# A change to a kernel

A Trainium2 kernel in raw Bass. Each change is traced through the code before it is run; then its result is given, and at the end why.

## The inputs

From the reference program:

~~~python
D_MODEL = 1024
BATCH = 1
SEQ = 1024
DEPTH = 1
D_MIX = 2 * D_MODEL
D_CONV = D_MIX // 2
D_LRU = D_MIX - D_CONV
CONV_GROUPS = 8
LRU_HEADS = 8
LRU_HEAD_DIM = D_LRU // LRU_HEADS
CONV_KERNEL = 31
SHORT_CONV = 4
LRU_C = 8.0
D_IN = 3 * D_CONV + 2 * D_LRU
EPS = 1e-6
GRID_W = 64
CTX_LEN = 256
N_MIXERS = 2
M_HEADS = 4
M_DV = D_MODEL // M_HEADS
M_DK = M_DV // 2
M_CHUNK = 128
M_PROJ = 2 * M_HEADS * M_DK + 2 * M_HEADS * M_DV + 4 * M_HEADS
F_GROUPS = 8
F_GROUP_DIM = D_MODEL // F_GROUPS
FFN_DIM = 2816
CONV_W = 3
_drawn_inputs = setup_inputs
def setup_inputs(seed=0):
    out = dict(first_inputs(seed))
    for name, value in second_inputs(seed + 1).items():
        if name != "x":
            out[name + "_2"] = value
    return out
def setup_inputs(seed=0):
    import zlib
    import numpy as np
    out = dict(_drawn_inputs(seed))
    spreads = {}
    factors = {'dw_b': 3.961,
     'cln_b': 6.651,
     'pw2_b': 3.675,
     'br': 8.0,
     'bi': 5.924,
     'ffn_conv_b_2': 7.823}
    for name, (base, spread) in spreads.items():
        noise = np.random.default_rng([zlib.crc32(name.encode()), seed]).standard_normal(out[name].shape)
        drawn = base * np.exp(spread * noise) if base else spread * noise
        out[name] = __import__('jax').numpy.asarray(drawn.astype(out[name].dtype))
    for name, factor in factors.items():
        out[name] = (out[name] * factor).astype(out[name].dtype)
    return out
~~~

## The kernel

This version passes the check below. Parts that the changes do not touch are left out, as marked.

~~~python
from contextlib import ExitStack
import concourse.bass as bass
from concourse import mybir
F32 = mybir.dt.float32
F32R = mybir.dt.float32r
ALU = mybir.AluOpType
ACT = mybir.ActivationFunctionType
ds = bass.ds
P = 128
EPS = 1e-6
BIG = 1e30
GRID = 64
def block_pair_kernel(nc, A, out):
    x, ctx = A["x"][0], A["ctx_2"][0]
    SEQ, D = x.shape
    CTX = ctx.shape[0]
    KD = D // P
    NT = SEQ // P
    NC = CTX // P
# ... lines 20 to 23 left out
    HEADS, DK, DV = 4, P, D // 4
    ALL = CTX + SEQ
    NCH = ALL // P
    HQ = HEADS * DK
    MP = A["m_in_w_2"].shape[2]
    GATE_ROW = MP - 4 * HEADS
# ... lines 30 to 32 left out
    VW = DV + 1
# ... lines 34 to 42 left out
    qkvo_d = dram("qkvo_d", [NCH, P, GATE_ROW // P, P])
# ... lines 44 to 76 left out
    with ExitStack() as ctxs:
# ... lines 78 to 93 left out
        for a, b, n in (("xsh", "w_ok", KD), ("xsl", "va_ok", KD), ("i_ok", "kw_ok", KD), ("r_ok", "t_ps", KD), ("th_ok", "e_ok", KD),
                        ("m2", "q2_ok", KD), ("mult_ok", "d_ok", KD), ("lx_sb", "s_ps", KD), ("ls_sb", "den_ps", KD), ("a_ok", "num_ps", KD),
# ... lines 96 to 112 left out
        def ev(name):
            name = shared.get(name, (name, 0))[0]
            if name not in sems:
                sems[name] = sem(name)
            return sems[name]
        BEGIN_AT_ONE = ("cs_free0", "cs_free1", "res_free0", "res_free1", "msum_ok", "xs_ok",
                        "lru_y", "v_ok", "cs_out", "proj_out0", "proj_out1", "h_out0", "h_out1",
                        "ffn_conv", "ffn_silu", "act_sb",
                        "cs_sb", "p_ok", "num_free", "act_out", "bx", "h_sb0", "h_sb1")
        def at(name, n):
            return ev(name), n + (1 if name in BEGIN_AT_ONE else shared.get(name, (name, 0))[1])
        with nc.sbuf_tensor("mod_tiles", [P, 2 * KD, SEQ], F32) as mod_t:
# ... lines 125 to 127 left out
        with nc.sbuf_tensor("ctx_memory", [P, 4 * SEQ], F32) as ctx_mem:
# ... lines 129 to 135 left out
        with nc.sbuf_tensor("combined_tokens", [P, 4, KD // 2, SEQ // 2], F32R) as CT:
# ... lines 137 to 163 left out
        rec_t = [sb(f"rec{d}", [P, HEADS]) for d in range(2)]
        PSA = ctxs.enter_context(nc.psum_tensor("PS", [P, 4 * SEQ], F32))
        PS = [PSA[:, SEQ * b:SEQ * (b + 1)] for b in range(4)]
# ... lines 167 to 196 left out
        ctx_t = SCR[:, VP + LP + 3 * SEQ:].rearrange("p (c d) -> p c d", c=NC)
# ... lines 198 to 205 left out
        H = [strips(mod_t[:, 0:KD, :], n) for n in range(4)] + [halves(ctx_mem[:, SEQ * n:SEQ * (n + 1)]) for n in range(4)]
        H_GATE = [strips(mod_t[:, KD:2 * KD, :], n) for n in range(4)] + [strips(B1, n) for n in range(4)]
        H_PS = (1, 0, 1, 2, 3, 2, 3, 2)
        def head(n, h):
            return H[n][:, h // 2, DV * (h % 2):DV * (h % 2 + 1)]
# ... lines 211 to 242 left out
        def bank_read(q):
            s, i = divmod(q, 7)
# ... lines 245 to 255 left out
        M = []
        for d, flat in enumerate((b1, b2)):
# ... lines 258 to 263 left out
            loaded = [("q", HQ, HEADS), ("k", HQ, HEADS), ("U", HQ, HEADS), ("M", HQ, HEADS), ("va", HEADS * VW, HEADS)]
# ... lines 265 to 267 left out
            for slot, (buf, off) in enumerate(((SCR, d * n_loaded), (flat, second_slot))):
                take(buf, off, *loaded)
                m["slots"].append({name: m[name] for name, _, _ in loaded} | {
                    "qk": buf[:, off:off + 2 * HQ].rearrange("p (k n) -> p k n", n=P),
# ... lines 272 to 277 left out
            assert take(flat, tail, ("kw", HQ, HEADS), ("p", HQ, HEADS)) <= KD * SEQ
            M.append(m)
        NCOL = 3 * 2 * HEADS
        COLS = b1[:, M[0]["cols"]:M[0]["cols"] + NCH * NCOL].rearrange("p (c n) -> p c n", n=NCOL)
        ECOL = b2[:, M[1]["cols"]:M[1]["cols"] + NCH * 4 * HEADS].rearrange("p (c n) -> p c n", n=4 * HEADS)
        ROWS = ctx_mem[0:NCOL, 0:ALL]
        def chunk_of(n, d):
            if isinstance(n, int):
                return n if d == 0 else (NC - 1 - n if n < NC else NC + NCH - 1 - n)
            return n if d == 0 else n * -1 + (NC + NCH - 1)
        def gate_col(cols, q, n, d):
            return cols[:, ds(chunk_of(n, d), 1), (2 * q + d) * HEADS:(2 * q + d + 1) * HEADS].rearrange("p a h -> p (a h)")
# ... lines 290 to 308 left out
            return 2 * j + 1
        def lx_unit(i):
            return 2 * KD + 3 * i
        def ls_unit(i):
            return 2 * KD + 3 * i + (1 if i < KD - 1 else 2)
        def cs_unit(i):
            return 2 * KD + 3 * i + (2 if i < KD - 1 else 1)
        G1 = Product(KD)
        G2, G3 = Product(KD), Product(KD)
        CX = Product(HQ // P, tiles=HQ // P + 1)
        Q_TILES, QK_TILES = HQ // P, 2 * HQ // P
        V_PASSES = [(blocks, half) for blocks in (range(0, NCH // 2), range(NCH // 2, NCH)) for half in range(2)]
        V_STEP = KD // 4
        V_UNITS = 4 * len(V_PASSES)
        V_BLOCKS = NCH // 2
        GxG, Gx = Product(1), Product(QK_TILES + V_UNITS + KD, tiles=QK_TILES + KD)
        O_UNIT = 1 + QK_TILES + V_UNITS
        PAIR = GxG.T % 2
        STORES = [(1 + QK_TILES + KD - n + 1) // 2 for n in range(2)]
        v_bias = T[2]
        v_stage = [b1[:, 2 * ALL + LATE * D + HALF * n:2 * ALL + LATE * D + HALF * (n + 1)] for n in range(3)]
        def proj_index(e):
            return e if e <= QK_TILES else e + V_UNITS
        def v_bank(n):
            b = (4 + n) % 8
            return part(PS[b // 2], b % 2)
        def v_weights(t):
            return t[:].rearrange("p k n -> p (k n)").rearrange("p (k n) -> p k n", k=V_STEP)
        def num_bank(h):
            return part(PS[2 + h // 2], h % 2)[:, 0:VW]
        DEN = PSA[:, 2 * SEQ:4 * SEQ].rearrange("p (h c) -> p h c", c=HALF)[:, :, DV:VW].rearrange("p h o -> p (h o)")
        G5 = Product(2 * KD)
        KT_BANK = G5.T % 2
# ... lines 342 to 347 stand in the diff
        down = [(k, min(KD, KF - k)) for k in range(0, KF, KD)]
        G7 = [Product(KD * (1 + (k + kc == KF))) for k, kc in down]
        LAST, LAST_KC, OUT_T = len(down) - 1, down[-1][1], (T[2], T[4])
        OUT_BANK = [3, 2, 3, G7[LAST].T % 2]
        Y_BANK = [3, G7[LAST].T % 2] * 2
        X_BANK = [(G7[LAST].T + 1) % 2, 2] * 2
        LATE_T = (T[1], T[5], T[6], T[0])
        IN_PSUM = {name: n + 1 for n, name in enumerate(("o0", "o1", "o2", "x0", "o3", "y0", "x1", "y1", "x2", "x3", "y2", "y3"))}
        IN_SBUF = {name: n + 1 for n, name in enumerate(("o0", "o1", "o2", "x0", "o3", "x1", "x2", "x3"))}
        def squared(t):
            return t + 1 if t < KD else 2 * t + 1 - KD
        LAST_UNIT = Product.unit
        def cols_of(w, k0, kc, c):
            return w[k0 * P:(k0 + kc) * P, :].rearrange("(k p) n -> p k n", p=P)[:, :, ds(c, P)]
        class Chain:
            def __init__(self, eng, name):
                self.eng, self.sem, self.base, self.i, self.n, self.k = eng, ev(name), 0, 0, 0, 0
            def loop(self, i, n):
                self.base, self.i, self.n, self.k = self.base + self.k, i, n, 0
            def done(self, times):
                assert self.k == self.n, (self.k, self.n)
                self.base, self.i, self.n, self.k = self.base + self.n * times, 0, 0, 0
            def sig(self, ins):
                self.k += 1
                ins.then_inc(self.sem, 1)
            def wait(self, back=0):
                self.eng.wait_ge(self.sem, self.i * self.n + (self.base + self.k - back))
            def link(self, ins):
                self.sig(ins)
                self.wait()
        def bc(a, n):
            return a.rearrange("p (h o) -> p h o", o=1).to_broadcast([a.shape[0], a.shape[1], n])
        def recurrence(eng, prepare, heads, readout=None):
            def pair(k, at4, seq, seq_next, more=True):
# ... lines 382 to 384 left out
                heads(k, at4 // 2, at4 % 2, seq)
            assert NC == 2 and NT % 2 == 0
# ... lines 387 to 395 left out
        def place_of(j, d):
            return ORDER.index(j if d == 0 else NT - 1 - j)
        def indices(k, slot, d):
            n, x = 2 * k + slot, 4 * k + (2 * slot + d)
            return n, x, n + -NC, x + -2 * NC
        block = ctxs.enter_context(nc.Block())
        @block.sync
        def _(sp):
# ... lines 404 to 424 left out
            def ada_load(n):
                if n >= 3:
                    sp.wait_ge(*at("ada_summed", early_sums(n - 2)))
                h, k = divmod(n, KD)
                w, c = (mod_w, 2 * D) if h == 0 else (ada_w, D * (h - 1))
                sp.dma_start(ada_t[n % 3], w[P * k:P * (k + 1), c:c + D]).then_inc(ev(f"ada_in{n % 3}"), 16)
            for t in range(2 * KD):
                k, c = t % KD, (D, 0)[t // KD]
                sp.dma_start(mod_t[:, t, :], mod_w[P * k:P * (k + 1), c:c + D]).then_inc(ev(f"mod_in{t // 2}"), 16)
# ... lines 434 to 493 left out
            def proj_unit(t, s):
                if QK_TILES < t < O_UNIT:
                    (_, half), u = V_PASSES[(t - QK_TILES - 1) // 4], (t - QK_TILES - 1) % 4
# ... lines 497 to 500 left out
                col0 = MP - P if t == 0 else (t - 1) * P if t <= QK_TILES else 2 * HQ + D + (t - O_UNIT) * P
                unit(GxG.U + t, (GxG.U + s) % 2, cols_of(m_in_w, 0, KD, col0))
            def proj_store(e, s):
                sp.wait_ge(*at("proj_sb", e + 1))
                row = e - 1 if e <= QK_TILES else e - 1 + KD
                dst, src = (gates_d, stage[s][P - 4 * HEADS:P, :]) if e == 0 else \
                    (qkvo_d[NC:NCH, :, row, :].rearrange("c p t -> p c t"), stage[s][:, CTX:ALL].rearrange("p (c t) -> p c t", t=P))
# ... lines 508 to 519 left out
            for c in range(NC):
                sp.dma_start(qkvo_d[c, :, Q_TILES:2 * Q_TILES, :], kctx[:, :, P * c:P * (c + 1)]).then_inc(ev("kctx_out"), 16)
# ... lines 522 to 534 left out
            sp.wait_ge(*at("x2_out", 16 * KD // 2))
            sp.wait_ge(*at("kctx_out", 16 * NC))
            sp.dma_start(RI[0:HEADS, :], gates_d[0:HEADS, :]).then_inc(ev("rows_in"), 16)
            sp.dma_start(UN[0][32:32 + HEADS, :], gates_d[2 * HEADS:3 * HEADS, :]).then_inc(ev("rows_in"), 16)
            sp.dma_start(v_bias, A["m_in_b_2"][0][2 * HQ:2 * HQ + D].rearrange("(o n) -> o n", o=1).to_broadcast([P, D])).then_inc(ev("v_bias_in"), 16)
            proj_store(1, 1)
            for t in range(2, 4):
                proj_store(t, t % 2)
            sp.wait_ge(*at("lf_sb", 1))
            sp.dma_start(lf_d.rearrange("h (a w) -> (h a) w", w=W), LS[:, 0, :]).then_inc(ev("lf_out"), 16)
            sp.wait_ge(*at("lf_out", 16))
            sp.dma_start(RF[0:HEADS, :], lf_d[0:HEADS, :]).then_inc(ev("rows_in"), 16)
            sp.dma_start(UN[1][32:32 + HEADS, :], lf_d[HEADS:2 * HEADS, :]).then_inc(ev("rows_in"), 16)
            for t in range(6, Q_TILES + 3):
                proj_unit(t, t % 2)
                proj_store(t - 2, t % 2)
            def rows_store():
                sp.wait_ge(*at("rows_sb", 1))
                for q, (f, b) in enumerate(zip(RQ, UN)):
                    for d, r in enumerate((f[0:HEADS, :], b[32:32 + HEADS, :])):
                        row = (2 * q + d) * HEADS
                        dst, src = (rows_d[row:row + HEADS, :], r) if q < 3 else \
                            (um_d[d][:, (q - 3) * HEADS:(q - 2) * HEADS, :].rearrange("c h t -> h c t"), r.rearrange("h (c t) -> h c t", t=P))
                        sp.dma_start(dst, src).then_inc(ev("rows_out"), 16)
            def late_load(n):
                if n == 0:
                    sp.wait_ge(*at("rows_out", 16 * 10))
                if n >= 4:
                    sp.wait_ge(*at("late_summed", n - 3))
                h, k = divmod(n, KD)
                sp.dma_start(late_t[n % 4], ada_w[P * k:P * (k + 1), D * (EARLY + h):D * (EARLY + h + 1)]).then_inc(ev(f"late_in{n % 4}"), 16)
            def chunk_load(n, d, slot, outputs=True):
                m = M[d]["slots"][slot]
# ... lines 568 to 574 stand in the diff
                if t != QK_TILES + 1:
                    proj_unit(t + 2, t % 2)
                if t == QK_TILES:
                    proj_unit(t + 3, (t + 1) % 2)
                if t <= QK_TILES:
                    proj_store(t, t % 2)
                elif t > QK_TILES + 4 and (t - QK_TILES - 1) % 4 == 0 and t <= O_UNIT:
                    v_store((t - QK_TILES - 5) // 4)
                if t >= O_UNIT:
                    proj_store(t - V_UNITS, t % 2)
                if t == QK_TILES:
                    rows_store()
                if t == O_UNIT + 1:
                    sp.wait_ge(*at("rows_out", 16 * 10))
                    for n in range(3):
                        sp.wait_ge(*at(f"v_out{n}", 16 * len(range(n, NCH * 2, 3))))
                    sp.dma_start(ROWS, rows_d[0:NCOL, :]).then_inc(ev("gate_rows_in"), 16)
                    for d in range(2):
                        chunk_load(0, d, 0, False)
                h = 2 * (t - QK_TILES - 2)
                for n in range(h, h + 2) if 0 <= h < LATE * KD else range(0):
                    late_load(n)
            def half_unit(t):
                unit(G5.U + t, (G5.U + t) % 2, cols_of(m_out_w, 0, KD, t % KD * P))
            def gate_load(n):
                sp.dma_start(by_block(H_GATE[n]), qkvo_d[NC + ORDER[n], :, GATE_ROW // P - KD:GATE_ROW // P, :].rearrange("p (a b) t -> p a b t", a=2)).then_inc(ev(f"o_in{n % 4}"), 16)
            for t in range(Gx.n - 1, Gx.n + 1):
                half_unit(t - Gx.n + 1)
                if t == Gx.n:
                    sp.wait_ge(*at("late_summed", LATE * KD))
                    sp.wait_ge(*at("late_ps", 1))
                    for d in range(2):
                        chunk_load(1, d, 1, False)
                proj_store(t - V_UNITS, t % 2)
            for s in range(2):
                sp.wait_ge(*at(f"proj_out{s}", 16 * len(range(s, QK_TILES + 1, 2))))
# ... lines 611 to 623 left out
            sp.wait_ge(*at("num_free", 2 * NT * HEADS))
# ... lines 625 to 695 left out
        def _(pool):
# ... lines 697 to 799 left out
            def q2(j, d, slot):
                m = M[d]["slots"][slot]
                pool.wait_ge(*at("w_ok", 2 * j + (2 * NC + d + 1)))
                pool.wait_ge(*at("dc_ps", HEADS * 2 * j + HEADS * (2 * NC + d - 1)))
                tt(M[d]["q2"], m["q"], m["U"], ALU.mult).then_inc(ev("q2_ok"), 1)
            def masked(j, d, slot):
                M_t = M[d]["slots"][slot]["M"]
                pool.wait_ge(*at(f"chunk_in{d}{slot}", 48 * ((j + NC) // 2) + 48))
                tt(M_t, M_t, mask[d][:].rearrange("p (o t) -> p o t", o=1).to_broadcast([P, HEADS, P]), ALU.add).then_inc(ev("d_ok"), 1)
            def read_norm(n):
                pool.wait_ge(*at(f"h_rec{n // 2}", 1))
                t, q = H[n].rearrange("p a (b e) -> p a b e", b=2), slice(HEADS * n, HEADS * (n + 1))
                tt(t, t, small[:, 5, q].rearrange("p (a b e) -> p a b e", a=2, e=1).to_broadcast([P, 2, 2, DV]), ALU.mult).then_inc(ev("hn_ok"), 1)
            READ_AT = {NT + 5: (0,), NT + 6: (1,), NT + 7: (2, 3)}
            pool.wait_ge(*at("proj_out0", 16 * STORES[0]))
            for y in range(2 * NT):
                j, d = divmod(y, 2)
# ... lines 817 to 871 left out
            for q in range(LAST_Q):
                q_low(q)
                s, i = divmod(q, 7)
# ... lines 875 to 901 left out
        def _(act):
            step = Chain(act, "act_step")
            f = nc.scalar.activation
            def high(U, slot, kc=KD):
                act.wait_ge(landed[slot], U // 2 * 16 + 16)
                act.wait_ge(unit_used, U + 1)
                f(wh[slot][:, 0:kc, :], raw[slot][:, 0:kc, :], ACT.Copy).then_inc(hi_done, 1)
            def high_at(base, i, kc=KD):
                act.wait_ge(landed[base % 2], 16 * i + 16 * (base // 2 + 1))
                act.wait_ge(unit_used, 2 * i + (base + 1))
                f(wh[base % 2][:, 0:kc, :], raw[base % 2][:, 0:kc, :], ACT.Copy).then_inc(hi_done, 1)
# ... lines 913 to 933 left out
            for c in range(NT + NC):
# ... lines 935 to 942 left out
            f(small[:, 1, 0:NT + NC], small[:, 0, 0:NT + NC], ACT.Sqrt, scale=1.0 / D, bias=eps[:]).then_inc(ev("rms"), 1)
# ... lines 944 to 947 left out
            f(lam4[:, 1, :], lam4[:, 0, :], ACT.Exp, scale=-1.0).then_inc(ev("lam_e"), 1)
            act.wait_ge(*at("diag", 1))
            for c in range(NC):
                step.sig(f(ctx_t[:, c, :], ctx_t[:, c, :], ACT.Copy, scale=small[:, 2, NT + c:NT + c + 1]))
# ... lines 952 to 954 left out
            for c in range(NC):
                step.sig(f(SCR[:, VP:VP + 2 * SEQ].rearrange("p (k t) -> p k t", k=KD)[:, :, c * P:(c + 1) * P],
                           PS[c][:].rearrange("p (k t) -> p k t", k=KD), ACT.Copy))
# ... lines 958 to 968 left out
            def hi(U):
                act.wait_ge(landed[U % 2], 16 * (U // 2 + 1))
                act.wait_ge(unit_used, U + 1)
                f(wh[U % 2][:], raw[U % 2][:], ACT.Copy).then_inc(hi_done, 1)
            def gates_high(i):
# ... lines 974 to 976 left out
                f(g_wh, g_raw, ACT.Copy).then_inc(ev("g_high"), 1)
# ... lines 978 to 981 left out
            def lx_evac(i):
# ... lines 983 to 985 left out
                f(lxpad[:, SHORT - 1:SHORT - 1 + SEQ], PS[1][:], ACT.Copy).then_inc(ev("lx_sb"), 1)
                act.wait_ge(*at("lx_sb", i + 1))
                act.sem_inc(taken[1], 1)
            def side_mult(j, m):
# ... lines 990 to 992 left out
                f(side_tmp[m % 2][:, 0:SEQ - d], B1[:, j, 0:SEQ - d], ACT.Copy, scale=PJ[:, j, TAPS - 1 - d:TAPS - d]).then_inc(ev("side_tmp"), 1)
            def side_init(j):
# ... lines 995 to 998 left out
                f(side_t[j][:, 0:d], bias.to_broadcast([P, d]), ACT.Copy).then_inc(ev("side_init"), 1)
                f(side_t[j][:, d:SEQ], B1[:, j, 0:SEQ - d], ACT.Identity, scale=PJ[:, j, TAPS - 1 - d:TAPS - d], bias=bias).then_inc(ev("side_init"), 1)
            act.wait_ge(*at("xl_L1", KD))
            for j in range(KD):
# ... lines 1003 to 1013 left out
                f(vc_t, PS[0][:], ACT.Copy).then_inc(ev("vc_ok"), 1)
# ... lines 1015 to 1028 left out
            def xs_high(i):
                act.wait_ge(*at("xs_ok", i + 1))
                f(xsH, xs_t, ACT.Copy).then_inc(ev("xsh"), 1)
# ... lines 1032 to 1039 left out
            def lru_high(k):
# ... lines 1041 to 1046 left out
                f(XH[:, k, :], lru_out[k], ACT.Copy).then_inc(ev("xh_G1"), 1)
            for i in range(KD):
# ... lines 1049 to 1067 left out
                f(th_t, r_t, ACT.Tanh, scale=pj(i, 5)).then_inc(ev("th_raw"), 1)
                f(a_t, r_t, ACT.Exp, scale=pj(i, 4)).then_inc(ev("a_ok"), 1)
# ... lines 1070 to 1072 left out
                f(r_t, r_t, ACT.Copy, bias=1.0).then_inc(ev("th_ok"), 1)
# ... lines 1074 to 1090 left out
            def g1_evac(t):
# ... lines 1092 to 1094 left out
                f(B2[:, t, :], PS[b][:], ACT.Copy).then_inc(taken[b], 1)
# ... lines 1096 to 1113 left out
            for k in range(KD):
# ... lines 1115 to 1119 left out
                step.link(f(T[2 + k % 2], B1[:, k, :], ACT.Silu, scale=pcol("cln_g", k), bias=pcol("cln_b", k)))
                x_used(G1, "x_used_G1", k)
                f(XH[:, k, :], T[2 + k % 2], ACT.Copy).then_inc(ev("xh_G2"), 1)
            tiles(G2, None)
            for k in range(KD):
# ... lines 1125 to 1128 left out
                f(XH[:, k, :], B1[:, k, :], ACT.Copy).then_inc(ev("xh_G3"), 1)
# ... lines 1130 to 1139 left out
            for k in range(KD):
                f(XCH[:, k, :], cn[:, k, :], ACT.Identity, scale=SC[:, 4, k:k + 1], bias=ADA[:, k, 1:2]).then_inc(ev("xh_c"), 1)
# ... lines 1142 to 1145 left out
            for t in range(CX.n):
                b = (CX.T + t) % 2
                act.wait_ge(unit_used, CX.U + t + 3)
                f(kctx[:, t, :], PS[b][:, 0:CTX], ACT.Identity, bias=pcol("m_in_b", Q_TILES + t)).then_inc(ev("kctx_sb"), 1)
# ... lines 1150 to 1162 left out
            def proj(e, bias, ctx=False, fn=ACT.Identity, scale=None):
                s = e % 2
                b = (PAIR + s) % 2
                act.wait_ge(unit_used, proj_index(e) + (GxG.U + 3))
                act.wait_ge(*at(f"proj_out{s}", 8 * e - 8 * s))
                if ctx:
                    step.sig(f(stage[s][:, 0:CTX], PS[2 + s][:, 0:CTX], fn, bias=bias))
                step.sig(f(stage[s][:, CTX:ALL], PS[b][:], fn, bias=bias))
                step.wait()
                act.sem_inc(taken[b], 1)
                if scale is not None:
                    step.link(f(stage[s][:, CTX:ALL], stage[s][:, CTX:ALL], ACT.Copy, scale=scale))
                act.sem_inc(ev("proj_sb"), 1)
            def context_weights(n, d):
                U = M[d]["slots"][n]["U"]
                act.wait_ge(*at(f"chunk_in{d}{n}", 48))
                f(U, U, ACT.Exp).then_inc(ev("w_ok"), 1)
            high_at(GxG.U + 2, 0)
            proj(0, pcol("gate_b"), True)
            for t in range(1, QK_TILES + 1):
                if t >= 2:
                    high_at(GxG.U + t + 1, 0)
                proj(t, pcol("m_in_b", t - 1))
                if t == 3:
                    act.wait_ge(*at("f_in", 32))
                    step.link(f(LS[:, 1, :], LS[:, 0, :], ACT.Abs))
                    f(LS[:, 1, :], LS[:, 1, :], ACT.Exp, scale=-1.0).then_inc(ev("f_e"), 1)
            for t in range(QK_TILES + 1, O_UNIT):
                high_at(GxG.U + t + 1, 0)
            for k in range(KD):
                if k == KD - 2:
                    act.wait_ge(*at("cols_sb", 1))
                    f(ECOL, COLS[:, :, 2 * HEADS:NCOL], ACT.Exp).then_inc(ev("ecol"), 1)
                    for d in range(2):
# ... lines 1197 to 1202 stand in the diff
                m = M[d]["slots"][slot]
                n, x, j, y = indices(k, slot, d)
                act.wait_ge(*at(f"chunk_in{d}{slot}", 48 * k + 48))
                f(m["U"], m["U"], ACT.Exp).then_inc(ev("w_ok"), 1)
                act.wait_ge(*at("d_ok", y + 1))
# ... lines 1208 to 1213 stand in the diff
                if not seq:
                    return
                n, x, j, y = indices(k, slot, d)
                if j >= NT // 2:
                    return
                act.wait_ge(*at("rec_ok", y + 1))
                for h in range(HEADS):
                    f(head(place_of(j, d), h), num_bank(h)[:, 0:DV], ACT.Copy, scale=rec_t[d][:, h:h + 1]).then_inc(ev("num_free"), 1)
            def read_ssq(n):
                act.wait_ge(*at("hs_ok", n + 1))
                for h in range(HEADS):
                    p = slice(h * DV, (h + 1) * DV)
                    ins = f(T[6][:, p], head(n, h), ACT.Square, accum_out=small[:, 3, HEADS * (n % 4) + h:HEADS * (n % 4) + h + 1])
                step.link(ins)
            def read_root(n):
                q = slice(HEADS * (n % 4), HEADS * (n % 4 + 2))
                if n >= 4:
                    act.wait_ge(*at("hn_ok", n - 2))
                f(small[:, 4, q], small[:, 3, q], ACT.Sqrt, scale=1.0 / DV, bias=eps[:]).then_inc(ev("hrms"), 2)
            def read_high(n):
                act.wait_ge(*at("yT_ok", n + 1))
                if n == 4:
                    act.wait_ge(*at("xl_r", 4))
                f(columns(XH, n), by_block(H[n]), ACT.Copy).then_inc(ev("xh_r"), 1)
            def readout(w):
                if w >= 1:
                    read_ssq(w - 1)
                if w in (2, 4):
                    read_root(w - 2)
                if w == 6:
                    read_high(0)
                if w == 7:
                    for n in range(1, 4):
                        read_high(n)
            for d in range(2):
                context_weights(1, d)
            recurrence(act, weights, heads, readout=readout)
            def y_evac(t):
                high_at(G5.U + 2 + t, 0)
                b, h = (G5.T + t) % 2, t // KD
                act.wait_ge(unit_used, G5.U + t + 3)
                if t == KD:
                    act.wait_ge(*at("yT_ok", NT))
                f(part(B1[:, t % KD, :], h), part(PS[b], h), ACT.Copy).then_inc(ev("y_sb"), 1)
# ... lines 1258 to 1318 left out
            def q_high(q):
                s, i = divmod(q, 7)
# ... lines 1321 to 1328 left out
                f(ring(wh, q), weights_of(i), ACT.Copy).then_inc(ev("q_hi"), 1)
            def tok_high(i, k):
# ... lines 1331 to 1336 left out
                if i in (2, 3):
                    ins = f(dst, t, ACT.Copy)
# ... lines 1339 to 1341 left out
            def first_gate(p):
# ... lines 1343 to 1346 left out
                f(T[0], PS[b][:], ACT.Copy).then_inc(ev("g_sb"), 1)
                f(T[1], PS[b][:], ACT.Identity, scale=pcol("ffn_conv_w", c + KF), bias=pcol("ffn_conv_b_2", c)).then_inc(ev("g_sb"), 1)
# ... lines 1349 to 1355 left out
            def gate_centre(s, h):
# ... lines 1357 to 1359 left out
                f(part(T[1], h), part(T[0], h), ACT.Identity, scale=pcol("ffn_conv_w", s + KF), bias=pcol("ffn_conv_b_2", s)).then_inc(ev("gc_ok"), 1)
            def pair_copy(s):
# ... lines 1362 to 1364 left out
                f(US[:], bank_of(7 * s), ACT.Copy).then_inc(ev("pair_copy"), 1)
# ... lines 1366 to 1372 left out
            def down_high(g, first, end):
                for k in range(first, end):
# ... lines 1375 to 1383 left out
                    f(XH[:, k, :], act_tile(n), ACT.Copy).then_inc(ev("xh_G7"), 1)
# ... lines 1385 to 1431 left out
            def fin_copy(n):
# ... lines 1433 to 1435 left out
                f(OUT_T[n % 2], PS[OUT_BANK[n]][:], ACT.Copy).then_inc(ev("fin_sb"), 1)
            for g, (k0, kc) in enumerate(down):
# ... lines 1438 to 1446 left out
                else:
                    for t in range(2 * KD):
# ... lines 1449 to 1452 left out
                        row = part(B1[:, t % KD, :], t // KD)
                        f(part(T[3], t // KD), row, ACT.Square).then_inc(ev("zsq_ok"), 1)
                        if t >= KD:
                            f(row, row, ACT.Copy, scale=SC[:, 8, t - KD:t - KD + 1]).then_inc(ev("zsq_ok"), 1)
# ... lines 1457 to 1461 left out
            def residual_copy(n):
                act.wait_ge(*at("out_ps", IN_PSUM[f"x{n}"]))
                f(LATE_T[n], PS[X_BANK[n]][:], ACT.Copy).then_inc(ev("fin_sb"), 1)
# ... lines 1465 to 1472 left out
        def _(pe):
# ... lines 1474 to 1490 left out
            def tile(U, slot, ps, tk, nth, kc=KD, X=(XH, XL), n=SEQ, **kw):
                pe.wait_ge(lo_done, U + 3)
                pe.wait_ge(tk, nth + 1)
                product(ps, slot, kc, X, n, **kw).then_inc(unit_used, 1)
# ... lines 1495 to 1513 left out
            def tiles(g, opened=True, **kw):
                with pe.Fori(1 if opened else 0, g.n // 2) as i:
                    for s in range(2):
                        b = (g.T + s) % 2
                        tile(2 * i + (g.U + s), (g.U + s) % 2, PS[b], taken[b], i + (g.T + s) // 2, **kw)
            def group(g, ready=None, before=0, release=None, kc=KD, opened=False):
                def nth_tile(t, i, **kw):
                    b = (g.T + t) % 2
                    tile(2 * i + (g.U + t), (g.U + t) % 2, PS[b], taken[b], i + (g.T + t) // 2, kc, **kw)
# ... lines 1523 to 1568 left out
            def scale_tile(k):
                pe.wait_ge(*at(f"mod_in{k // 2}", 32))
                scale_columns(mod_t[:, k, :], CA[:, k, 0:1])
# ... lines 1572 to 1581 left out
            for c in range(NC):
# ... lines 1583 to 1626 left out
            def l1_tile(U, b, nth, **kw):
                tile(U, U % 2, PS[b], taken[b], nth, **kw)
# ... lines 1629 to 1690 left out
            def proj_tile(e, **kw):
                U, b = GxG.U + proj_index(e), (GxG.T + e) % 2
                if e in (QK_TILES + 1, QK_TILES + 2):
                    pe.wait_ge(*at("v_sb", 14 + 2 * b))
                tile(U, U % 2, PS[b], taken[b], (GxG.T + e) // 2, **kw)
            for e in range(2, QK_TILES + 1):
                proj_tile(e)
            def v_block(n, c, U, u):
                if u == 0:
                    if n >= 8:
                        pe.wait_ge(*at("v_sb", n - 7))
                    elif n >= 4:
                        b = n // 2 - 2
                        last = GxG.T + QK_TILES - (GxG.T + QK_TILES - b) % 2
                        pe.wait_ge(taken[b], last // 2 + 2)
            def v_pass(p, blocks):
                for u in range(4):
                    U = GxG.U + QK_TILES + 1 + 4 * p + u
                    pe.wait_ge(lo_done, U + 3)
                    W_H, W_L = v_weights(wh[U % 2]), v_weights(wl[U % 2])
                    for kk in range(V_STEP):
                        k = V_STEP * u + kk
                        for i, c in enumerate(blocks):
                            if k == 0:
                                v_block(V_BLOCKS * p + i, c, U, u)
                            X_H, X_L, t0 = (XCH, XCL, P * c) if c < NC else (XH, XL, P * (c - NC))
                            for m, (X, W) in enumerate(((X_H, W_H), (X_H, W_L), (X_L, W_H))):
                                last = mm(v_bank(V_BLOCKS * p + i), X[:, k, t0:t0 + P], W[:, kk, :], start=(k == 0 and m == 0), stop=(k == KD - 1 and m == 2))
                            if k == KD - 1 and i < V_BLOCKS - 1:
                                last.then_inc(ev("v_ps"), 1)
                    last.then_inc(unit_used, 1)
            for p, (blocks, _) in enumerate(V_PASSES):
                v_pass(p, blocks)
            def late_column(first, step_n):
                if step_n < LATE * KD // 2:
                    c = first + step_n
                    ins = mm(LATE_PS[:, c:c + 1], late_acc[:, c * P:(c + 1) * P], ones[:], start=True, stop=True)
                    if c == LATE * KD - 1:
                        ins.then_inc(ev("late_ps"), 1)
            for e in range(QK_TILES + 1, QK_TILES + KD - 3):
                proj_tile(e)
            pe.wait_ge(*at("late_summed", LATE * KD))
            proj_tile(QK_TILES + KD - 3, narrow=lambda n: late_column(0, n))
            proj_tile(QK_TILES + KD - 2, narrow=lambda n: late_column(LATE * KD // 2, n))
            pe.wait_ge(*at("gate_rows_in", 16))
            for c in range(NCH):
                last = nc.tensor.transpose(PS[3][:, NCOL * c:NCOL * (c + 1)], ROWS[:, P * c:P * (c + 1)], ident[0:NCOL, 0:NCOL])
            last.then_inc(ev("cols_ps"), 1)
            for e in range(QK_TILES + KD - 1, QK_TILES + KD + 1):
                proj_tile(e)
            def bank_taken(b):
                pe.wait_ge(taken[b], (G5.T + 1 - b) // 2 + 1)
            def scores(k, slot, d, seq):
                m = M[d]["slots"][slot]
                n, x, j, y = indices(k, slot, d)
                pe.wait_ge(*at(f"chunk_in{d}{slot}", 48 * k + 48))
# ... lines 1747 to 1761 stand in the diff
            def heads(k, slot, d, seq):
                m, w = M[d]["slots"][slot], M[d]
                n, x, j, y = indices(k, slot, d)
                final = is_final(x)
                def outputs(h):
                    if y:
                        pe.wait_ge(*at("num_free", HEADS * (y - 1) + h + 1))
                    mm(num_bank(h), w["p"][:, h, :], m["va"][:, h, :], start=True, stop=False)
                    mm(num_bank(h), w["q2"][:, h, :], w["C"][:, h, :], start=False, stop=True).then_inc(ev("num_ps"), 1)
                def update(h):
                    seen = HEADS * x + (h - 1 if h else -1)
                    if seen > 0:
                        pe.wait_ge(*at("c_ok", seen))
                    if x == 0 and h == 1:
                        bank_taken(1 - KT_BANK)
                    mm(DC[h % 2], w["kw"][:, h, :], m["va"][:, h, :], start=True, stop=True).then_inc(ev("dc_ps"), 1)
                if x == 0:
                    pe.wait_ge(*at("rec_zero", 1))
                if seq:
                    pe.wait_ge(*at("p_ok", y + 1))
                    pe.wait_ge(*at("q2_ok", y + 1))
                    pe.wait_ge(*at("c_ok", HEADS * (x - 1)))
                    for h in range(2):
                        outputs(h)
                if not final:
                    pe.wait_ge(*at("kw_ok", x + 1))
                for h in range(2):
                    if not final:
                        update(h)
                    if seq:
                        outputs(h + 2)
                if not final:
                    for h in range(2, HEADS):
                        update(h)
            def read_transposes(n):
                b = H_PS[n]
                pe.wait_ge(*at("hn_ok", n + 1))
                if n == 0:
                    pe.wait_ge(*at("kw_ok", 2 * NCH - 2))
                    pe.wait_ge(*at("c_ok", HEADS * (2 * NCH - 2)))
                elif n == 1:
                    pe.wait_ge(*at("p_ok", 2 * NT))
                elif n == 2:
                    pe.wait_ge(*at("yT_ok", 1))
                elif n in (3, 4):
                    pe.wait_ge(*at("num_free", 2 * NT * HEADS))
# ... lines 1808 to 1815 left out
            recurrence(pe, scores, heads, readout=readout)
# ... lines 1817 to 2004 left out
        def _(dve):
# ... lines 2006 to 2023 left out
            def diagonals(dst, n, event):
                step.link(V.reciprocal(small[:, 2, 0:n], small[:, 1, 0:n]))
                step.link(V.tensor_scalar(small[:, 3, 0:NT], small[:, 2, 0:NT], float(D), None, ALU.mult))
                V.tensor_tensor(dst.rearrange("p (c t) -> p c t", t=P), ident[:].rearrange("p (o t) -> p o t", o=1).to_broadcast([P, NT, P]),
                                bc(small[:, 3, 0:NT], P), ALU.mult).then_inc(ev(event), 1)
            BY_DVE = [[k for k in range(KD) if q or k not in BY_PE] for q in range(2)]
            def mod_sum(q, n):
# ... lines 2031 to 2033 left out
                if n == 0:
                    ins = V.tensor_scalar(o, mod_t[:, t, :], CA[:, k, 0:1], None, ALU.mult)
                else:
                    ins = V.scalar_tensor_tensor(out=o, in0=mod_t[:, t, :], scalar=CA[:, k, 0:1], in1=o, op0=ALU.mult, op1=ALU.add)
# ... lines 2038 to 2047 left out
            diagonals(T[3], NT + NC, "diag")
# ... lines 2049 to 2280 left out
            def g3(t, s, i, ps, tk):
                row = B2[:, ds(t, 1), :].rearrange("p a t -> p (a t)")
                step.link(V.tensor_tensor(T[2], ps[:], row, ALU.add))
                dve.sem_inc(tk, 1)
                dve.wait_ge(*at(f"res_in{s}", 16 * i + 16))
                stt(out=row, in0=T[2], scalar=SC[:, 1, :][:, ds(t, 1)], in1=T[s], op0=ALU.mult, op1=ALU.add).then_inc(ev("x1_ok"), 1)
# ... lines 2287 to 2314 left out
            for dst, q, event in ((T[6], 1, "n1_diag"), (T[3], 0, "n1_diag1")):
                V.tensor_tensor(dst.rearrange("p (c t) -> p c t", t=P), ident[:].rearrange("p (o t) -> p o t", o=1).to_broadcast([P, NT, P]),
                                bc(small[:, 3, NT * q:NT * (q + 1)], P), ALU.mult).then_inc(ev(event), 1)
# ... lines 2318 to 2359 left out
            step.link(V.tensor_tensor(by_chunk(RZ), bc(mprev[:], P), by_chunk(RM), ALU.subtract))
# ... lines 2361 to 2363 left out
            def late_sums(first, end):
                for n in range(first, end):
                    h, k = divmod(n, KD)
# ... lines 2367 to 2369 left out
            def v_evac(p):
                half = V_PASSES[p][1]
                for n in range(V_BLOCKS * p, V_BLOCKS * (p + 1)):
                    i = n - V_BLOCKS * p
                    if i < V_BLOCKS - 1:
                        dve.wait_ge(*at("v_ps", (V_BLOCKS - 1) * p + i + 1))
                    else:
                        dve.wait_ge(unit_used, GxG.U + QK_TILES + 4 * (p + 1) + 3)
                    if n >= 3:
                        dve.wait_ge(*at(f"v_out{n % 3}", 16 * (n // 3)))
                    V.tensor_tensor(v_stage[n % 3], v_bank(n), part(v_bias, half), ALU.add).then_inc(ev("v_sb"), 1)
            dve.wait_ge(*at("rows_out", 16 * 10))
            dve.wait_ge(*at("v_bias_in", 16))
            late_sums(0, 4)
            for p in range(len(V_PASSES)):
                v_evac(p)
                late_sums(4 + 8 * p, min(12 + 8 * p, LATE * KD))
            dve.wait_ge(*at("late_ps", 1))
            step.link(V.tensor_tensor(ADA[:, ready:6 * KD, 0], LATE_PS, pvec("ada_b_2", 6 * KD)[:, ready:6 * KD], ALU.add))
            step.link(V.tensor_tensor(SC[:, 6, :], ADA[:, 2 * KD:3 * KD, 0], pvec("post_mix_g_2", KD), ALU.mult))
            step.link(stt(out=SC[:, 7, :], in0=ADA[:, 4 * KD:5 * KD, 0], scalar=1.0, in1=pvec("pre_ffn_g_2", KD), op0=ALU.add, op1=ALU.mult))
            step.link(V.tensor_tensor(SC[:, 8, :], ADA[:, 5 * KD:6 * KD, 0], pvec("post_ffn_g_2", KD), ALU.mult))
            dve.wait_ge(*at("rows_out", 16 * 10))
            dve.wait_ge(*at("cols_ps", 1))
            V.tensor_copy(COLS, PS[3][:, 0:NCH * NCOL].rearrange("p (c n) -> p c n", n=NCOL)).then_inc(ev("cols_sb"), 1)
            for d in range(2):
                step.link(V.memset(M[d]["C"], 0.0))
                for m in M[d]["slots"]:
                    step.link(V.memset(m["va"][:, :, DV:VW], 1.0))
            dve.sem_inc(ev("rec_zero"), 1)
            dve.wait_ge(*at("cols_sb", 1))
            dve.wait_ge(*at("ecol", 1))
            step.link(V.tensor_scalar(ECOL[:, :, 0:2 * HEADS], ECOL[:, :, 0:2 * HEADS], float(DK) ** 0.5, None, ALU.mult))
# ... lines 2403 to 2415 stand in the diff
                last = P - 1 if d == 0 else 0
                def update(h):
                    dve.wait_ge(*at("dc_ps", HEADS * x + (h + 1)))
                    C = M[d]["C"][:, h, :]
                    stt(out=C, in0=C, scalar=M[d]["slots"][slot]["U"][:, h, last:last + 1], in1=DC[h % 2],
                        op0=ALU.mult, op1=ALU.add).then_inc(ev("c_ok"), 1)
                if not final:
                    dve.wait_ge(*at("w_ok", x + 1))
                    for h in range(2):
                        update(h)
                if seq:
                    dve.wait_ge(*at("num_ps", HEADS * (y + 1)))
                    if y >= 2:
                        dve.wait_ge(*at("num_free", HEADS * (y - 1)))
                    r = rec_t[d][:]
                    step.link(stt(out=r, in0=DEN, scalar=-1.0, in1=gate_col(ECOL, 0, n, d), op0=ALU.mult, op1=ALU.max))
                    step.link(V.tensor_tensor(r, DEN, r, ALU.max))
                    V.reciprocal(r, r).then_inc(ev("rec_ok"), 1)
                if not final:
                    for h in range(2, HEADS):
                        update(h)
                if add:
                    q = place_of(j, d)
                    dve.wait_ge(*at("num_free", NT * HEADS))
                    dve.wait_ge(*at("rec_ok", y + 1))
                    for h in range(HEADS):
                        stt(out=head(q, h), in0=num_bank(h)[:, 0:DV], scalar=rec_t[d][:, h:h + 1], in1=head(q, h),
                            op0=ALU.mult, op1=ALU.add).then_inc(ev("num_free"), 1)
                if not final:
                    dve.wait_ge(*at("c_ok", HEADS * x + HEADS))
                    dve.sem_inc(ev(f"chunk_free{d}"), 1)
                if add:
                    dve.wait_ge(*at("num_free", HEADS * (y + 1)))
# ... lines 2449 to 2453 left out
            def read_norm(n):
# ... lines 2455 to 2460 left out
                V.tensor_tensor(t, t, small[:, 5, q].rearrange("p (a b e) -> p a b e", a=2, e=1).to_broadcast([P, 2, 2, DV]), ALU.mult).then_inc(ev("hn_ok"), 1)
# ... lines 2462 to 2598 left out
            for g, (k0, kc) in enumerate(down):
                def down_evac(t, s, i, ps, tk, g=g):
                    row = B1[:, ds(t, 1), :].rearrange("p a t -> p (a t)")
                    ins = V.tensor_copy(row, ps[:]) if g == 0 else V.tensor_tensor(row, ps[:], row, ALU.add)
# ... lines 2603 to 2613 left out
            def last_evac(t):
                b, h = (G7[LAST].T + t) % 2, t // KD
                dve.wait_ge(unit_used, G7[LAST].U + t + 3)
                row = part(B1[:, t % KD, :], h)
                V.tensor_tensor(row, part(PS[b], h), row, ALU.add).then_inc(ev("z_ok"), 1)
                dve.wait_ge(*at("z_ok", LAST * KD + t + 1))
                dve.sem_inc(taken[b], 1)
            def final(k, c, n):
                row, scaled = B1[:, k, c:c + n], part(PS[3], k % 2)
                step.link(stt(out=scaled, in0=row, scalar=SC[:, 8, k:k + 1], in1=PS[2][:, HALF + c % HALF:HALF + c % HALF + n], op0=ALU.mult, op1=ALU.mult))
                V.tensor_tensor(row, scaled, B2[:, k, c:c + n], ALU.add).then_inc(ev("fin_ok"), 1)
# ... lines 2625 to 2662 left out
~~~

## The check

Each version is built for the chip and then run in the instruction-level simulator with its race detector on. The run must end, and the outputs must be finite and agree with the reference within bounds. A version can fail by a data race, a semaphore race, a deadlock, NaN or inf, wrong values, a read of memory that it has not written, or a refusal by the build. The simulator fills memory that was never written with NaN and refuses most reads of bytes that still belong to an earlier tile.

## Change 1, to the kernel above

~~~diff
--- before.py
+++ after.py
@@ -342,6 +342,19 @@
         assert KT_BANK == H_PS[0]
         KT, QK = PS[KT_BANK][:, 0:HQ], PS[1 - KT_BANK][:, 0:HQ]
         DC = [PS[b][:, HALF:HALF + VW] for b in (KT_BANK, 1 - KT_BANK)]
+        def chunk_at(j, d):
+            return j if d == 0 else NT - 1 - j
+        def met_before(j):
+            return j >= NT // 2
+        def kept(first_row, c):
+            row, n = first_row + (0 if c >= NT // 2 else KD // 2), max(c, NT - 1 - c) - NT // 2
+            return mod_t[:, row:row + KD // 2, P * n:P * (n + 1)]
+        def kept_scores(c):
+            return kept(0, c)
+        def kept_keys(c):
+            return kept(KD, c)
+        def keys_kept(y):
+            return max(y - 1, 0)
         G6 = Product(4, units=8, tiles=2)
         PAIRS, HK = KF - 2, KD // 2
         LAST_Q = 7 * PAIRS
@@ -568,7 +581,9 @@
                 if n >= 2:
                     sp.wait_ge(*at(f"chunk_free{d}", n - 1))
                 c = chunk_of(n, d)
-                sp.dma_start(m["qk" if outputs else "k"], qkvo_d[c, :, 0 if outputs else Q_TILES:QK_TILES, :]).then_inc(ev(f"chunk_in{d}{slot}"), 16)
+                again = n - NC >= NT // 2
+                name, r0, r1 = ("q", 0, Q_TILES) if again else ("qk", 0, QK_TILES) if outputs else ("k", Q_TILES, QK_TILES)
+                sp.dma_start(m[name], qkvo_d[c, :, r0:r1, :]).then_inc(ev(f"chunk_in{d}{slot}"), 16)
                 sp.dma_start(m["va"][:, :, 0:DV], v_d[c].rearrange("p (h e) -> p h e", h=HEADS)).then_inc(ev(f"chunk_in{d}{slot}"), 16)
                 sp.dma_start(m["UM"], um_d[d, c].rearrange("(o h) t -> o h t", o=1).to_broadcast([P, 2 * HEADS, P])).then_inc(ev(f"chunk_in{d}{slot}"), 16)
             for t in range(Q_TILES + 1, Gx.n - 1):
@@ -1197,6 +1212,14 @@
                         context_weights(0, d)
                 high_at(GxG.U + O_UNIT + k + 1, 0)
                 proj(QK_TILES + 1 + k, pcol("m_in_b", QK_TILES + KD + k), False, ACT.Sigmoid, pcol("m_norm_g_2", k))
+            def keep(y):
+                j, d = divmod(y, 2)
+                c = chunk_at(j, d)
+                if j:
+                    act.wait_ge(*at("kw_ok", 2 * NC + y + 1))
+                    f(kept_keys(c), KT.rearrange("p (h n) -> p h n", h=HEADS), ACT.Copy).then_inc(ev("keys_kept"), 1)
+                act.wait_ge(*at("p_ok", y + 1))
+                f(kept_scores(c), QK.rearrange("p (h n) -> p h n", h=HEADS), ACT.Copy).then_inc(ev("scores_kept"), 1)
             def weights(k, slot, d, seq):
                 if not seq:
                     return
@@ -1208,6 +1231,8 @@
                 for h in range(HEADS):
                     ins = f(m["M"][:, h, :], m["M"][:, h, :], ACT.Exp, scale=-1.0, bias=gate_col(COLS, 0, n, d)[:, h:h + 1])
                 ins.then_inc(ev("e_ok"), 1)
+                if not met_before(j):
+                    keep(y)
                 if y == 4:
                     second(G5)
             def heads(k, slot, d, seq):
@@ -1747,15 +1772,20 @@
                 if x == 0:
                     pe.wait_ge(*at("cols_sb", 1))
                     bank_taken(KT_BANK)
+                if seq and met_before(j):
+                    return
                 if not is_final(x):
                     if x:
                         pe.wait_ge(*at("kw_ok", x))
+                    if seq and y >= 3:
+                        pe.wait_ge(*at("keys_kept", keys_kept(y - 1)))
                     for h in range(HEADS):
                         last = nc.tensor.transpose(KT[:, h * P:(h + 1) * P], m["k"][:, h, :], ident[:])
                     last.then_inc(ev("t_ps"), 1)
                 if seq:
                     if y:
                         pe.wait_ge(*at("p_ok", y))
+                        pe.wait_ge(*at("scores_kept", y))
                     for h in range(HEADS):
                         last = mm(QK[:, h * P:(h + 1) * P], m["k"][:, h, :], m["q"][:, h, :], start=True, stop=True)
                     last.then_inc(ev("s_ps"), 1)
@@ -2403,13 +2433,24 @@
             def weigh(k, slot, d, seq):
                 m, w = M[d]["slots"][slot], M[d]
                 n, x, j, y = indices(k, slot, d)
+                again, c = seq and met_before(j), chunk_at(j, d)
                 if not is_final(x):
-                    dve.wait_ge(*at("t_ps", x + 1))
-                    V.tensor_tensor(w["kw"], KT.rearrange("p (h n) -> p h n", h=HEADS), bc(gate_col(ECOL, 1, n, d), P), ALU.mult).then_inc(ev("kw_ok"), 1)
+                    if again:
+                        dve.wait_ge(*at("keys_kept", NT - 2))
+                        keys = kept_keys(c)
+                    else:
+                        dve.wait_ge(*at("t_ps", x + 1))
+                        keys = KT.rearrange("p (h n) -> p h n", h=HEADS)
+                    V.tensor_tensor(w["kw"], keys, bc(gate_col(ECOL, 1, n, d), P), ALU.mult).then_inc(ev("kw_ok"), 1)
                 if seq:
-                    dve.wait_ge(*at("s_ps", y + 1))
+                    if again:
+                        dve.wait_ge(*at("scores_kept", NT))
+                        scores = kept_scores(c)
+                    else:
+                        dve.wait_ge(*at("s_ps", y + 1))
+                        scores = QK.rearrange("p (h n) -> p h n", h=HEADS)
                     dve.wait_ge(*at("e_ok", y + 1))
-                    V.tensor_tensor(w["p"], QK.rearrange("p (h n) -> p h n", h=HEADS), m["M"], ALU.mult).then_inc(ev("p_ok"), 1)
+                    V.tensor_tensor(w["p"], scores, m["M"], ALU.mult).then_inc(ev("p_ok"), 1)
             def heads(k, slot, d, seq):
                 n, x, j, y = indices(k, slot, d)
                 final, add = is_final(x), seq and j >= NT // 2
~~~

### Trace

1. The diff, hunk by hunk.
   - Setup: adds `chunk_at`, `met_before`, `kept`, `kept_scores`, `kept_keys` and `keys_kept`. The storage is `mod_t`, rows 0..7 for scores and rows 8..15 for keys.
   - SP `chunk_load`: on a second meeting loads only `q` in place of `qk`.
   - ACT: adds `keep(y)`, which copies KT and QK from PSUM to `mod_t` and increments `keys_kept` and `scores_kept`.
   - ACT `weights`: calls `keep(y)` after `e_ok` when `j < 4`.
   - PE `scores`: returns early when `j >= 4`; otherwise adds waits on the two new semaphores.
   - DVE `weigh`: takes keys and scores from `mod_t` when `j >= 4`.

2. Indices. NT=8, NC=2, NCH=10, HEADS=4; `j = n - 2`, `x = 4k + 2slot + d`, `y = x - 4 = 2j + d`. For d=1, `chunk_of` gives 11-n, so n=2 gives 9, which is token chunk 7; `chunk_at(0, 1)` is 7. At j=0..3, direction 0 meets chunks 0,1,2,3 and direction 1 meets 7,6,5,4. At j=4..7 they meet 4..7 and 3..0. Each second meeting names a chunk already stored by the other direction. The raw score product and the transposed key do not depend on direction; the gates enter through `m["M"]` and `ECOL` afterwards. The values agree.

3. Slots in `kept`. Chunks 3,2,1,0 give n=0,1,2,3 in rows +4..+7. Chunks 4,5,6,7 give n=0,1,2,3 in rows +0..+3. That is eight disjoint [P,4,128] areas per kind, in columns 0..511. Key rows are 8..15 and score rows 0..7, so the kinds never meet.

4. Does this hit H or H_GATE, which also lie in `mod_t`? `H[n] = strips(mod_t[:, 0:KD, :], n)` has shape [P,2,512] per strip, by `head`. The body of `strips` is left out. `y_evac` writes `part(B1[:, t % KD, :], h)` with no wait on `yT_ok` for h=0, and waits `yT_ok` NT only at t == KD, before h=1. H_GATE[4..7] are strips of B1, so this points to strips in columns 512..1023. On that reading the kept areas use the complementary half. Other tenants of the left half in this phase are not visible; the printed `mod_t` readers, `mod_sum` and `scale_tile`, belong to the opening phase.

5. The loads. `again` is n >= 6. `m["q"]` receives `qkvo_d[c, :, 0:4, :]`, four tiles of 128 as `m["q"][:, h, :]` is used. Three DMAs of 16 remain, so `chunk_in` still reaches 48 per trip. Does anything read `m["k"]` of these chunks? Its two PE readers, the transpose and the score matmul, are behind the early return. The PE wait on `chunk_in` precedes the return, so `va` stays guarded. Pool's `masked` also waits for 48. Context loads, with `outputs=False`, still fetch k.

6. KT handover, j < 4. DVE reads KT and increments `kw_ok` to x+1. ACT waits `kw_ok` at 2*NC+y+1 = x+1, then copies, so the two readers do not share the bank at once. PE must not overwrite before the copy.
   - Keys are kept for y=2..7, six increments.
   - At y=3 PE waits for `keys_kept(2)` = 1, the copy of y=2.
   - At y=5 it waits for 3, copies 2,3,4; at y=7 for 5, copies 2..6.
   - At y=1 and y=2 the previous step kept no keys, so the wait is rightly absent.

   All six are needed by DVE's `keys_kept` >= NT-2 = 6.

7. Are keys of j=0 missed? They are chunks 0 and 7, met again at j=7, x=18,19. The body of `is_final` is left out, but `read_transposes` waits for exactly 2*NCH-2 = 18 `kw_ok`, so those two make no `kw`. No unwritten key area is read: second meetings x=12..17 take chunks 4,3,5,2,6,1, stored at j=3,2,1.

8. QK handover. ACT waits `p_ok` y+1, copies, and increments `scores_kept`. PE at y waits `p_ok` y and `scores_kept` y: at y=1 one copy, at y=7 seven. DVE later waits for NT = 8. `p_ok` begins at one, but both sides use `at`. DC lies at columns HALF onward, a different 2 KiB bank from KT and QK, so the copies do not collide with the DC writes.

9. After y=7, who next overwrites KT and QK? `read_transposes(0)` waits `kw_ok` 18. DVE reached the thirteenth `kw_ok` only after `keys_kept` 6, so ACT's last KT read is ordered. For QK, n=1 waits `p_ok` 16, behind `scores_kept` 8. Both close transitively.

10. What did the removed `t_ps` and `s_ps` waits guard? At x, DVE overwrites `w["kw"]`, which PE `update` of x-2 reads. DVE's `heads(x-2)` waits `dc_ps` up to HEADS*(x-2)+4, and lies before `weigh(x)` if the recurrence prepares one step ahead; its body is partly left out. For `w["p"]`, DVE's heads(y-2) waits `num_ps` HEADS*(y-1), covering those reads. DVE also needs every `mod_t` store complete: it waits for full counts, so this read-after-write is closed.

11. Deadlock. ACT's `keep(y)` waits for DVE `weigh(y)`, which needs `e_ok` y+1, already issued just above, and `t_ps`/`s_ps` from PE. PE scores(y) needs only copies up to y-1, earlier on ACT. PE may first run heads(y-2), whose outputs wait for `num_free` HEADS*(y-3)+h+1, satisfied by ACT heads(y-3), earlier still. DVE's preceding heads need `num_free` of older steps too. With preparation one step ahead no cycle forms. At x=12 DVE waits for keep(7), which depends on weigh(7), earlier on DVE. This closes too.

12. Counts at j >= 4. `t_ps` stops at 12 and `s_ps` at 8; printed waits x+1 and y+1 are made only in the not-again branches. `w_ok`, `e_ok`, `kw_ok`, `p_ok` and `dc_ps` keep their totals. The shared names use fixed offsets for the second user; lines 96 to 112, where a third user might appear, are left out. Two more semaphores are taken, against the 256 on the core, of which some are reserved; the total cannot be formed.

13. Legality. ACT reads fp32 PSUM and writes fp32 SBUF; DVE `tensor_tensor` has two SBUF inputs starting at partition 0, so no quadrant difference arises. The PSUM page of the Trainium skill allows ACT and DVE reads there, provided they are kept apart per bank and quadrant, as steps 6 and 8 establish. No allocation grows.

14. Weighing. No printed line yields a fault. The riskiest new access is the reuse of `mod_t` columns 0..511: the `yT_ok` condition in `y_evac` supports its separation from H, while an unseen tenant remains possible. The riskiest handover, KT into `kept_keys`, is closed by `pe.wait_ge(*at("keys_kept", keys_kept(y - 1)))`. The forecast is a pass.

Verdict before the run: it passes the check (chance of passing: 77 in 100).

### Result

The version passed the check. It also gave the right result on a Trainium2 chip.

## Why change 1 passed

A near version failed with a data race:

~~~text
PsumBankConflict: PSUM bank conflict (core 0): DVE READ(PS) and the earlier Activation READ(PS) both use PSUM bank 0, partitions 0-31, and nothing orders them: the earlier instruction is Activation instruction #404 and engine DVE is only synchronized with Activation instructions through #403.
Prior Instruction I-3547 : ACT Activation wait:S[lx_sb_then_s_ps]>=9 out=[dt.float32@mod_tiles_set+4480:[[16384, 128], [1024, 4], [1, 128]]] in=[dt.float32@PS_set:[[4096, 128], [1, 512]], 0, 1, 0] func=ActivationFunctionType.Copy  update:S[scores_kept]++1
[cut]
~~~

From that version to this one:

~~~diff
--- before.py
+++ after.py
@@ -1213,4 +1213,12 @@
                 high_at(GxG.U + O_UNIT + k + 1, 0)
                 proj(QK_TILES + 1 + k, pcol("m_in_b", QK_TILES + KD + k), False, ACT.Sigmoid, pcol("m_norm_g_2", k))
+            def keep(y):
+                j, d = divmod(y, 2)
+                c = chunk_at(j, d)
+                if j:
+                    act.wait_ge(*at("kw_ok", 2 * NC + y + 1))
+                    f(kept_keys(c), KT.rearrange("p (h n) -> p h n", h=HEADS), ACT.Copy).then_inc(ev("keys_kept"), 1)
+                act.wait_ge(*at("p_ok", y + 1))
+                f(kept_scores(c), QK.rearrange("p (h n) -> p h n", h=HEADS), ACT.Copy).then_inc(ev("scores_kept"), 1)
             def weights(k, slot, d, seq):
                 if not seq:
@@ -1224,22 +1232,17 @@
                     ins = f(m["M"][:, h, :], m["M"][:, h, :], ACT.Exp, scale=-1.0, bias=gate_col(COLS, 0, n, d)[:, h:h + 1])
                 ins.then_inc(ev("e_ok"), 1)
+                if not met_before(j):
+                    keep(y)
                 if y == 4:
                     second(G5)
-            def keep(y):
-                j, d = divmod(y, 2)
-                c = chunk_at(j, d)
-                if j:
-                    act.wait_ge(*at("t_ps", 2 * NC + y + 1))
-                    f(kept_keys(c), KT.rearrange("p (h n) -> p h n", h=HEADS), ACT.Copy).then_inc(ev("keys_kept"), 1)
-                act.wait_ge(*at("s_ps", y + 1))
-                f(kept_scores(c), QK.rearrange("p (h n) -> p h n", h=HEADS), ACT.Copy).then_inc(ev("scores_kept"), 1)
             def heads(k, slot, d, seq):
+                if not seq:
+                    return
                 n, x, j, y = indices(k, slot, d)
-                if seq and not met_before(j):
-                    act.wait_ge(*at("rec_ok", y + 1))
-                    for h in range(HEADS):
-                        f(head(place_of(j, d), h), num_bank(h)[:, 0:DV], ACT.Copy, scale=rec_t[d][:, h:h + 1]).then_inc(ev("num_free"), 1)
-                if -1 <= y < NT - 1:
-                    keep(y + 1)
+                if j >= NT // 2:
+                    return
+                act.wait_ge(*at("rec_ok", y + 1))
+                for h in range(HEADS):
+                    f(head(place_of(j, d), h), num_bank(h)[:, 0:DV], ACT.Copy, scale=rec_t[d][:, h:h + 1]).then_inc(ev("num_free"), 1)
             def read_ssq(n):
                 act.wait_ge(*at("hs_ok", n + 1))
~~~

The easiest place to break was the new reader of KT and QK. ACT and DVE now both read the same PSUM bank, and the Trainium skill's PSUM page counts two simultaneous reads by different engines on one bank and quadrant as a collision. The message applies the same rule.

`keep` therefore waits for DVE's own completion: `act.wait_ge(*at("p_ok", y + 1))` before copying QK, and `kw_ok` at `2 * NC + y + 1` before copying KT. DVE cannot come back early, because PE waits for `scores_kept` at y, and for `keys_kept` from y=3, before refilling the bank that DVE's next `s_ps` or `t_ps` wait needs.

At y=0 the near version's copy of QK waited only on `s_ps`, which also releases DVE, so nothing ordered the two reads. Its message fits y=0. `lx_sb_then_s_ps` >= 9 is `s_ps` 1 after KD=8 earlier counts. The output offset 4480 is row 4 plus column 384, which is `kept_scores(0)`. QK is `PS[1 - KT_BANK]` = PS[0], bank 0, because `KT_BANK == H_PS[0]` is 1. The DVE instruction is not printed in the part shown; it is likely `weigh`'s multiply of QK into `w["p"]`.

The simulator passed this version, and the separate chip run also gave the right result.

The trace in hindsight. The forecast was right. Steps 6 and 8 decided it: ACT copies only after `kw_ok` and `p_ok`, and PE refills only after the copies. Step 13 ties this to the bank and quadrant rule, which is what the near version broke. Step 14 ranks the `mod_t` reuse and PE's `keys_kept` wait above the read against read order, though step 6 had closed that order for KT.



Step 4 inferred the columns of `strips`, and steps 7, 10, 11 and 12 leaned on the left-out `is_final`, `recurrence` and shared-name lines. The passing run found no clash, cycle or miscount there, though it does not show the layout itself.

To carry over. When a second engine is given a read of a PSUM bank that another engine already reads, check that it waits on the first reader's completion, not on the producer's signal that releases both, and that the producer waits for the new reader before refilling.
